# A change to a kernel

A Trainium2 kernel in Tile. Each change is traced through the code before it is run; then its result is given, and at the end why.

## The inputs

From the reference program:

~~~python
D_MODEL = 1024
BATCH = 1
SEQ = 1024
DEPTH = 1
DEC_BATCH = 8
DEC_SEQ = 4
PAST_LEN = 8192
PAGE_SIZE = 128
MIX_WIDTH = D_MODEL
A_WIDTH = MIX_WIDTH // 2
B_WIDTH = MIX_WIDTH - A_WIDTH
A_HEAD_DIM = 128
A_KEY_DIM = 128
A_HEADS = A_WIDTH // A_HEAD_DIM
A_QK = A_HEADS * A_KEY_DIM
CONV_WIDTH = 31
CHUNK = 64
EPS = 1e-6
IN_WIDTH = A_QK + A_QK + A_WIDTH + A_WIDTH + 2 * B_WIDTH + B_WIDTH
kernel_name = "hymba_hgrn2_conformer_conv_step"
_drawn_inputs = setup_inputs
def setup_inputs(seed: int = 0) -> dict:
    key = jax.random.key(seed)
    ks = jax.random.split(key, 16)
    f32 = jnp.float32
    return {
        "x_prompt": jax.random.normal(ks[0], (BATCH, SEQ, D_MODEL), f32),
        "x_sample": jax.random.normal(ks[1], (DEC_BATCH, DEC_SEQ, D_MODEL), f32),
        "state_hgrn": 0.5 * jax.random.normal(ks[2], (DEPTH, DEC_BATCH, A_HEADS, A_KEY_DIM, A_HEAD_DIM), f32),
        "state_conv": 0.5 * jax.random.normal(ks[3], (DEPTH, DEC_BATCH, CONV_WIDTH - 1, B_WIDTH), f32),
        "norm_in_g": 1.0 + 0.05 * jax.random.normal(ks[4], (DEPTH, D_MODEL), f32),
        "w_in": jax.random.normal(ks[5], (DEPTH, D_MODEL, IN_WIDTH), f32) * D_MODEL ** -0.5,
        "lb_logits": 0.5 * jax.random.normal(ks[6], (DEPTH + 1, A_QK), f32),
        "hgrn_norm_g": 1.0 + 0.05 * jax.random.normal(ks[7], (DEPTH, A_HEAD_DIM), f32),
        "b_glu": 0.02 * jax.random.normal(ks[8], (DEPTH, 2 * B_WIDTH), f32),
        "conv_w": jax.random.normal(ks[9], (DEPTH, CONV_WIDTH, B_WIDTH), f32) * CONV_WIDTH ** -0.5,
        "conv_b": 0.02 * jax.random.normal(ks[10], (DEPTH, B_WIDTH), f32),
        "ln_g": 1.0 + 0.05 * jax.random.normal(ks[11], (DEPTH, B_WIDTH), f32),
        "ln_b": 0.02 * jax.random.normal(ks[12], (DEPTH, B_WIDTH), f32),
        "w_out": jax.random.normal(ks[13], (DEPTH, MIX_WIDTH, D_MODEL), f32) * MIX_WIDTH ** -0.5,
        "final_norm_g": 1.0 + 0.05 * jax.random.normal(ks[14], (D_MODEL,), f32),
    }
def setup_inputs(seed=0):
    import zlib
    import numpy as np
    out = dict(_drawn_inputs(seed))
    spreads = {}
    factors = {'hgrn_norm_g': 2.821, 'b_glu': 2.808, 'conv_b': 5.86, 'ln_g': 4.094, 'ln_b': 8.0}
    for name, (base, spread) in spreads.items():
        noise = np.random.default_rng([zlib.crc32(name.encode()), seed]).standard_normal(out[name].shape)
        drawn = base * np.exp(spread * noise) if base else spread * noise
        out[name] = __import__('jax').numpy.asarray(drawn.astype(out[name].dtype))
    for name, factor in factors.items():
        out[name] = (out[name] * factor).astype(out[name].dtype)
    return out
~~~

## The kernel

This version passes the check below. Parts that the changes do not touch are left out, as marked.

~~~python
import math
from contextlib import ExitStack
from functools import partial
import concourse.bass as bass
import concourse.tile as tile
from concourse import mybir
from concourse.masks import make_identity
F32 = mybir.dt.float32
BF16 = mybir.dt.bfloat16
F32R = mybir.dt.float32r
U8 = mybir.dt.uint8
I32 = mybir.dt.int32
AF = mybir.ActivationFunctionType
ALU = mybir.AluOpType
AX = mybir.AxisListType
P = 128
D = 1024
SEQ = 1024
NB = 8
NS = 4
ST = NB * NS
TOK = SEQ + ST
MB = 352
KO = 8
H = 4
CW = 31
PAD = CW - 1
UW = PAD + SEQ
UEND = UW + NB * (PAD + NS)
EPS = 1e-6
LB_MIN = 0.02
VPOS = 4
LEAD = 10.0
HU = 3
NWARM = 12
X1 = 2
LHP = 2000
HP = 3000
BQ, BF, BI, BZA, BGA, BGB, BZB = 0, 4, 8, 12, 16, 20, 24
C_HG = 0
C_BGLU = 1
C_CW = 9
C_CB = C_CW + 4 * CW
C_LNG = C_CB + 4
C_LNB = C_LNG + 4
C_LOG = C_LNB + 4
C_END = C_LOG + 8
LEVELS = (64, 32, 16, 8, 4, 2, 1)
NMASK = 2 + len(LEVELS)
class Clock:
    def __init__(self, eng, cost):
        self.eng, self.cost, self.ns = eng, cost, 0.0
    def __getattr__(self, name):
        f = getattr(self.eng, name)
        def g(*a, **k):
            self.ns += self.cost(name, a, k)
            return f(*a, **k)
        return g
def _free(ap):
    n = 1
    for d in ap.shape[1:]:
        n *= d
    return n
def _dve_ns(name, a, k):
    n = _free(a[0])
    return 90 + n / 0.96 * (2 if "scan" in name else 1)
def _pe_ns(name, a, k):
    rhs = k.get("rhs")
    n = _free(a[0])
    if rhs is None:
        return 109
    return max(107, n / 2.4) if rhs.dtype == F32R else max(60, 4 * n / 2.4)
def emit(nc, tc, h, fast, flag_out=None):
    HW = 6 if fast else 5
    with ExitStack() as ctx:
        pool = ctx.enter_context(tc.tile_pool(name="sb%d" % fast, bufs=1))
        psp = ctx.enter_context(
            tc.tile_pool(name="ps%d" % fast, bufs=1, space=bass.MemoryType.PSUM)
        )
        def sb(shape, tag, bufs=1, dt=F32):
            return pool.tile(shape, dt, tag=tag, name=tag, bufs=bufs)
        def big(dt=F32, w=TOK):
            return pool.tile([P, 4, w], dt, tag="big", name="big", bufs=6)
        def bank(tag, bufs):
            return psp.tile([P, 512], F32, tag=tag, name=tag, bufs=bufs)
        def mmbank():
            return bank("mm", 4)
        def aux():
            return bank("aux", 2)
        S = nc.scalar
        V, T = Clock(nc.vector, _dve_ns), Clock(nc.tensor, _pe_ns)
        ident = sb([P, P], "ident")
        make_identity(nc, ident)
        eps = sb([P, 1], "eps")
        nc.vector.memset(eps, EPS)
        avgr = sb([P, P], "avg", dt=F32R)
        avg = avgr.bitcast(F32)
        av = sb([P, P], "st", 5)
        nc.vector.memset(av, 1.0 / P)
        nc.vector.tensor_copy(avgr, av)
        xT = [[big(F32R) for _ in range(2)] for _ in range(2)]
        wih = big(F32R, D).rearrange("p a (b n) -> p (a b) n", n=512)
        wil = []
        gin = sb([P, D], "u", 2)
        vt = sb([P, 8, 512], "vt")
        vs = sb([P, P], "vs")
        xsT = sb([P, KO, ST], "ho", 2)
        X = {"raw": 1, "u": 2, "wh": 2, "qkg": 5}
        XTAG = ("raw", "u", "wh", "wh", "raw", "qkg", "u", "wh", "qkg")
        def load_x(tb):
            n = P if tb < 8 else ST
            xr = sb([P, D], XTAG[tb], X[XTAG[tb]])
            src = h["xp"][tb * P : (tb + 1) * P, :] if tb < 8 else h["xs"]
            nc.sync.dma_start(xr[0:n, :], src)
            return xr, n
        def prep_x(tb, xr, n):
            sq = sb([P, 1], "ss", 4)
            junk = sb([P, D], "hw", HW, BF16)
            S.activation(junk[0:n, :], xr[0:n, :], AF.Square, accum_out=sq[0:n, :])
            S.activation(sq[0:n, :], sq[0:n, :], AF.Ln, bias=eps[0:n, :], scale=1.0 / D)
            S.activation(sq[0:n, :], sq[0:n, :], AF.Exp, scale=-0.5)
            V.scalar_tensor_tensor(
                xr[0:n, :], xr[0:n, :], sq[0:n, :], gin[0:n, :], ALU.mult, ALU.mult
            )
            for hf in range(2):
                tp = aux() if hf else mmbank()
                for k in range(4):
                    ko = hf * 4 + k
                    T.transpose(
                        tp[:, k * n : (k + 1) * n],
                        xr[0:n, ko * P : (ko + 1) * P],
                        ident[0:n, 0:n],
                    )
                src = tp[:, 0 : 4 * n].rearrange("p (k t) -> p k t", t=n)
                hi = xT[0][hf][:, :, tb * P : tb * P + n]
                S.copy(hi, src)
                if tb == 8:
                    S.copy(xsT[:, 4 * hf : 4 * hf + 4, :], src)
                V.tensor_tensor(
                    xT[1][hf][:, :, tb * P : tb * P + n], src, hi.bitcast(F32), ALU.subtract
                )
        def v_block(tb):
            ps = bank(("ops", "ptps")[tb % 2], 1)
            i = 0
            for ko in range(KO):
                for a, b in ((0, 0), (0, 1), (1, 0)):
                    T.matmul(
                        ps,
                        lhsT=xT[a][ko // 4][:, ko % 4, tb * P : (tb + 1) * P],
                        rhs=wih[:, ko, :] if b == 0 else wil[ko // 2][:, ko % 2, :],
                        start=(i == 0),
                        stop=(i == 23),
                    )
                    i += 1
            S.copy(vt[:, tb, :], ps)
        def col_tiles(ps, n, first, last, lhsT, w):
            for j in range(4):
                T.matmul(
                    ps[j * ST : (j + 1) * ST, 0:n],
                    lhsT=lhsT,
                    rhs=w(j),
                    start=first,
                    stop=last,
                    tile_position=(0, j * ST),
                )
        S.preload_act_table_set("natural_log_exp_and_others")
        warm = mmbank()
        for _ in range(NWARM):
            T.matmul(warm[:, 0:P], lhsT=avg, rhs=avg, start=True, stop=True)
        xs = {0: load_x(0)}
        nc.sync.dma_start(gin, h["gin"].partition_broadcast(P))
        wrs = []
        for j in range(4):
            wr = sb([P, 2, 512], "wraw" if j < 2 else "wl", 2)
            nc.sync.dma_start(wr, h["wi"][:, 2 * j : 2 * j + 2, :])
            wrs.append(wr)
            if j == X1:
                xs[1] = load_x(1)
        xs[8] = load_x(8)
        prep_x(0, *xs[0])
        for j in range(4):
            dst = wih[:, 2 * j : 2 * j + 2, :]
            S.copy(dst, wrs[j])
            wil.append(sb([P, 2, 512], "qkg", 5, F32R))
            V.tensor_tensor(wil[j], wrs[j], dst.bitcast(F32), ALU.subtract)
            if j == X1:
                prep_x(1, *xs[1])
        prep_x(8, *xs[8])
        vps = mmbank()
        for j in range(4):
            for k in range(2):
# ... lines 192 to 201 left out
        for tb in range(2, 8):
# ... lines 203 to 222 left out
        nc.gpsimd.memset(rsts, 1.0)
        nc.gpsimd.memset(rsts.rearrange("p (c t) -> p c t", t=NS)[:, :, 0:1], 0.0)
        pts = [sb([P, 2, P], "pt%d" % i) for i in range(2)]
        for t in pts:
            nc.gpsimd.memset(t, 0.0)
        qzs = [sb([P, NB * (ST + NS)], "qz%d" % i) for i in range(1)]
        for t in qzs:
            nc.gpsimd.memset(t, 0.0)
        bones = sb([P, P], "bones")
        nc.sync.dma_start(bones, h["bones"])
        ptss = sb([P, ST], "pts")
        nc.gpsimd.memset(ptss, 0.0)
# ... lines 235 to 239 left out
        lt = sb([P, 12], "lt")
        V.tensor_tensor(lt[:, 0:4], l0, l1, ALU.max)
        V.tensor_tensor(lt[:, 4:8], l0, lt[:, 0:4], ALU.subtract)
        V.tensor_tensor(lt[:, 8:12], l1, lt[:, 0:4], ALU.subtract)
# ... lines 244 to 251 left out
        wv4 = cols[:, C_CW : C_CW + 4 * CW].rearrange("p (c j) -> p c j", j=CW)
        V.tensor_tensor(
            wsum.rearrange("p (c j) -> p c j", j=15), wv4[:, :, 0:30:2], wv4[:, :, 1:30:2], ALU.add
        )
        V.tensor_tensor(
            cb2, cols[:, C_CB : C_CB + 4], cols[:, C_CB : C_CB + 4], ALU.add
        )
        def load_w(blk):
            with tc.high_priority(HP):
                wr = sb([P, KO, P], "wraw", 2)
                nc.sync.dma_start(wr, h["win"][blk])
                hi = sb([P, KO, P], "wh", 2, F32R)
                lo = sb([P, KO, P], "wl", 2, F32R)
                S.copy(hi, wr)
                V.tensor_tensor(lo, wr, hi.bitcast(F32), ALU.subtract)
            return hi, lo
        def after(ins, prev):
            tc.add_manual_dep(
                getattr(ins, "ins", ins),
                getattr(prev, "ins", prev).name,
                mybir.DependencyInfo(mybir.DependencyClass.NoSync, mybir.DependencyReason.DATA),
                reason="activation table sets in batches",
            )
        def lnexp_after(prev):
            after(S.preload_act_table_set("natural_log_exp_and_others"), prev)
        bg = []
        hq = []
        hdone = set()
        def step(q):
            while q:
                try:
                    next(q[0])
                    return
                except StopIteration:
                    q.pop(0)
        def drain(n=1):
            for _ in range(n):
                step(bg)
        def pump():
            for _ in range(HU):
                step(hq)
            while bg and V.ns < T.ns + LEAD * 1000:
                step(bg)
        def project(w, evac, ndrain, nbs=(2, 0, 1), more=()):
            pss = []
            for nb in range(3):
                ps = mmbank()
                i = 0
                for ko in range(KO):
                    for a, b in ((0, 0), (0, 1), (1, 0)):
                        T.matmul(
                            ps[:, 0:MB],
                            lhsT=w[b][:, ko, :],
                            rhs=xT[a][ko // 4][:, ko % 4, nb * MB : (nb + 1) * MB],
                            start=(i == 0),
                            stop=(i == 23),
                        )
                        i += 1
                pss.append(ps)
                if nb < 2 and ndrain:
                    pump()
            with tc.high_priority(HP):
                last = None
                for nb in nbs:
                    for ins in evac(nb, pss[nb][:, 0:MB]):
                        if last is not None:
                            after(ins, last)
                        last = ins
                for f in more:
                    ins = f()
                    after(ins, last)
                    last = ins
                if last is not None:
                    lnexp_after(last)
            if ndrain:
                pump()
        def act_into(dst, func, bias=0.0):
            def f(nb, ps):
                return [S.activation(dst[:, nb * MB : (nb + 1) * MB], ps, func, bias=bias)]
            return f
        cv = big()
        late = {}
        def hgrn(hd, q, k, g):
            vcols = slice(hd * P, (hd + 1) * P)
            rows = slice(hd * ST, (hd + 1) * ST)
            ptps = late["ptps"]
            st = None
            for hf in range(2):
                c0 = hf * 512
                gv = g[:, c0 : c0 + 512]
                qv = q[:, c0 : c0 + 512]
                kv = k[:, c0 : c0 + 512]
                def hw():
                    return sb([P, 512], "hw", HW)
                def rel(blk, idx, src=gv, n=512, mk=hw):
                    d = mk()
                    v = src.rearrange("p (c t) -> p c t", t=blk)
                    V.tensor_tensor(
                        d.rearrange("p (c t) -> p c t", t=blk),
                        v,
                        v[:, :, idx : idx + 1].to_broadcast([P, n // blk, blk]),
                        ALU.subtract,
                    )
                    return d
                def level(hs, src=gv, n=512, mk=hw, qq=qv, kk=kv):
                    blk = 2 * hs
                    d = rel(blk, hs - 1, src, n, mk)
                    d3 = d.rearrange("p (c t) -> p c t", t=blk)
                    q3 = qq.rearrange("p (c t) -> p c t", t=blk)
                    k3 = kk.rearrange("p (c t) -> p c t", t=blk)
                    l, r = slice(0, hs), slice(hs, blk)
                    S.activation(d3[:, :, l], d3[:, :, l], AF.Exp, scale=-1.0)
                    S.activation(d3[:, :, r], d3[:, :, r], AF.Exp)
                    V.tensor_tensor(d3[:, :, l], d3[:, :, l], k3[:, :, l], ALU.mult)
                    V.tensor_tensor(d3[:, :, r], d3[:, :, r], q3[:, :, r], ALU.mult)
                    return d
                def base(blk, idx, src=gv, n=512, mk=hw, qq=qv, kk=kv):
                    d = rel(blk, idx, src, n, mk)
                    kb = mk()
                    S.activation(kb, d, AF.Exp, scale=-1.0)
                    S.activation(d, d, AF.Exp)
                    V.tensor_tensor(kb, kb, kk, ALU.mult)
                    V.tensor_tensor(d, d, qq, ALU.mult)
                    return d, kb
                def masked(dst, src, m):
                    V.copy_predicated(dst, m, src)
                eg = sb([P, 4], "eg", 2)
                S.activation(eg, gv.rearrange("p (c t) -> p c t", t=P)[:, :, P - 1], AF.Exp)
                ki = hw()
                for c in range(4):
                    S.activation(
                        ki[:, c * P : (c + 1) * P],
                        gv[:, c * P : (c + 1) * P],
                        AF.Exp,
                        bias=gv[:, (c + 1) * P - 1 : (c + 1) * P],
                        scale=-1.0,
                    )
# ... lines 389 to 392 left out
                kT = sb([P, 512], "ho", 2)
# ... lines 394 to 503 left out
            def sm():
                return sb([P, ST], "sm", 8)
# ... lines 506 to 612 left out
            lo = sb([P, 512], "ho", 2, F32R)
            hi = sb([P, 512], "ho", 2, F32R)
# ... lines 615 to 626 left out
        def conv(c, u):
            y = cv[:, c, 0:SEQ]
            def tap(j):
                return cols[:, C_CW + c * CW + j : C_CW + c * CW + j + 1]
            us = u[:, UW:UEND].rearrange("p (b t) -> p b t", t=PAD + NS)
            wv = cols[:, C_CW + c * CW : C_CW + (c + 1) * CW]
            ys = cv[:, c, SEQ:TOK].rearrange("p (b t) -> p t b", t=NS)
            for t2 in range(0, NS, 2):
                pr = sb([P, 2, NB, CW], "cq", 2)
                for t in range(2):
                    V.tensor_tensor(
                        pr[:, t],
                        us[:, :, t2 + t : t2 + t + CW],
                        wv.unsqueeze(1).to_broadcast([P, NB, CW]),
                        ALU.mult,
                    )
                V.tensor_reduce(ys[:, t2 : t2 + 2], pr, axis=AX.X, op=ALU.add)
            V.tensor_scalar(
                cv[:, c, SEQ:TOK], cv[:, c, SEQ:TOK], cols[:, C_CB + c : C_CB + c + 1], None, ALU.add
            )
            yield
# ... lines 648 to 653 left out
            cb = cols[:, C_CB + c : C_CB + c + 1]
            S.activation(q0, uo[:, 15:527], AF.Identity, bias=cb, scale=tap(30))
            S.activation(q1, ue[:, 15:527], AF.Copy, scale=tap(29))
            yield
            for i in range(14, -1, -1):
                lo = 15 - i
                for acc, src, w in (
                    (q0[:, lo:], uo[:, 15 : 527 - lo], tap(2 * i)),
                    (q1[:, lo - 1 :], ue[:, 15 : 527 - lo + 1], tap(2 * i + 1)),
                ):
                    if i == 14 and acc.shape[-1] == 512:
                        continue
                    V.scalar_tensor_tensor(acc, src, w, acc, ALU.mult, ALU.add)
                    yield
            V.tensor_tensor(sm, ue[:, 15:527], sm, ALU.add)
            S.activation(r, sm, AF.Identity, bias=cb2[:, c : c + 1], scale=tap(30))
            V.tensor_tensor(r, r, q0, ALU.subtract)
            yield
            V.tensor_tensor(r[:, 1:], r[:, 1:], q1[:, 0:511], ALU.subtract)
            V.tensor_tensor(q0, q0, q1, ALU.add)
            yield
            for i in range(14, -1, -1):
                lo = 15 - i
                w2 = wsum[:, c * 15 + i : c * 15 + i + 1]
                V.scalar_tensor_tensor(
                    r[:, lo:], sm[:, 0 : 512 - lo], w2, r[:, lo:], ALU.mult, ALU.add
                )
                yield
        def glu_evac(u, func, bias):
            us = u[:, UW:UEND].rearrange("p (b t) -> p b t", t=PAD + NS)
            def f(nb, ps):
                n = min(MB, SEQ - nb * MB)
                parts = [(u[:, PAD + nb * MB : PAD + nb * MB + n], ps[:, 0:n])]
                if n < MB:
                    parts.append((us[:, :, PAD:], ps[:, n:MB].rearrange("p (b t) -> p b t", t=NS)))
                out = []
                for dst, src in parts:
                    if func is not None:
                        out.append(S.activation(dst, src, func, bias=bias))
                    else:
                        V.scalar_tensor_tensor(dst, src, bias, dst, ALU.add, ALU.mult)
                return out
            return f
        order = []
        ORD = "gb0 ga0 gb1 ga1 f0 q0 f1 q1 gb2 ga2 f2 q2 gb3 ga3 f3 q3"
        order = [(t[:-1], int(t[-1])) for t in ORD.split()]
        order += [("za", c) for c in range(4)] + [("zb", c) for c in range(4)]
        base_of = {"gb": BGB, "ga": BGA, "f": BF, "q": BQ, "za": BZA, "zb": BZB}
        ws = [load_w(base_of[order[0][0]] + order[0][1])]
        cur = {}
        def silu_tile():
            return sb([P, TOK], "qkg", 5)
        ln_state = {"done": []}
        def mean(ps, hi, lo):
            T.matmul(ps, lhsT=avgr, rhs=hi, start=True, stop=False)
            T.matmul(ps, lhsT=avgr, rhs=lo, start=False, stop=True)
        def ln_pre():
            s = sb([P, TOK], "qkg", 5)
            V.tensor_tensor(s, cv[:, 0, :], cv[:, 1, :], ALU.add)
            V.tensor_tensor(s, s, cv[:, 2, :], ALU.add)
            ln_state["s"] = s
        zb = []
        def ln_main():
            s = ln_state["s"]
            for nb in range(3):
                cs = slice(nb * MB, (nb + 1) * MB)
                with tc.high_priority(LHP):
                    V.tensor_tensor(s[:, cs], s[:, cs], cv[:, 3, cs], ALU.add)
                    mp = bank("ptps", 1)
                    hi, lo = (sb([P, MB], "cq", 2, F32R) for _ in range(2))
                    S.activation(hi, s[:, cs], AF.Copy, scale=0.25)
                    V.scalar_tensor_tensor(
                        lo, s[:, cs], 0.25, hi.bitcast(F32), ALU.mult, ALU.subtract
                    )
                    mean(mp[:, 0:MB], hi, lo)
                    V.tensor_tensor(
                        cv[:, :, cs],
                        cv[:, :, cs],
                        mp[:, 0:MB].unsqueeze(1).to_broadcast([P, 4, MB]),
                        ALU.subtract,
                    )
                    sq = sb([P, 4, MB], "u", 2)
                    S.activation(sq, cv[:, :, cs], AF.Square, scale=0.5)
                    V.tensor_tensor(sq[:, 0:2], sq[:, 0:2], sq[:, 2:4], ALU.add)
                    V.tensor_tensor(sq[:, 0], sq[:, 0], sq[:, 1], ALU.add)
                    vp = aux()
                    hi, lo = (sb([P, MB], "cq", 2, F32R) for _ in range(2))
                    S.copy(hi, sq[:, 0])
                    V.tensor_tensor(lo, sq[:, 0], hi.bitcast(F32), ALU.subtract)
                    mean(vp[:, 0:MB], hi, lo)
                    r = sq[:, 1]
                    S.activation(r, vp[:, 0:MB], AF.Ln, bias=eps)
                    S.activation(r, r, AF.Exp, scale=-0.5)
                    V.tensor_tensor(
                        cv[:, :, cs],
                        cv[:, :, cs],
                        r.unsqueeze(1).to_broadcast([P, 4, MB]),
                        ALU.mult,
                    )
                ln_state["done"].append(nb)
                yield
        def ln_silu(c, nb):
            cs = slice(nb * MB, (nb + 1) * MB)
            return S.activation(
                cv[:, c, cs],
                cv[:, c, cs],
                AF.Silu,
                bias=cols[:, C_LNB + c : C_LNB + c + 1],
                scale=cols[:, C_LNG + c : C_LNG + c + 1],
            )
        def ln_gate(nb, cs=range(4)):
            ts = slice(nb * MB, (nb + 1) * MB)
            for c in cs:
                V.tensor_tensor(cv[:, c, ts], cv[:, c, ts], zb[c][:, ts], ALU.mult)
        for i, (kind, c) in enumerate(order):
            if i == VPOS:
                t0 = T.ns
                for tb in range(8):
                    v_block(tb)
                T.ns = t0
                ptps = bank("ptps", 1)
                V.memset(ptps, 0.0)
                late["ptps"] = ptps
                mixa = late["mixa"] = big()
            if i + 1 < len(order):
                ws.append(load_w(base_of[order[i + 1][0]] + order[i + 1][1]))
            w = ws.pop(0)
            nd = 1
            if kind == "gb":
                u = sb([P, 4 * MB], "u", 2)
                nc.gpsimd.memset(u[:, 0:PAD], 0.0)
                nc.sync.dma_start(
                    u[:, UW:UEND].rearrange("p (b t) -> p b t", t=PAD + NS)[:, :, 0:PAD], h["sc"][c]
                )
                cur["u"] = u
                project(
                    w, glu_evac(u, AF.Sigmoid, cols[:, C_BGLU + 4 + c : C_BGLU + 5 + c]), nd
                )
            elif kind == "ga":
                u = cur["u"]
                project(w, glu_evac(u, None, cols[:, C_BGLU + c : C_BGLU + c + 1]), nd)
                nc.sync.dma_start(h["o_cp"][c], u[:, SEQ:UW])
                nc.sync.dma_start(
                    h["o_cs"][c],
                    u[:, UW:UEND].rearrange("p (b t) -> p b t", t=PAD + NS)[:, :, NS:],
                )
                bg.append(conv(c, u))
                if c == 3:
                    def lnp():
                        ln_pre()
                        yield
                    bg.insert(len(bg) - 1, lnp())
                    bg.append(ln_main())
            elif kind == "f":
                kt = sb([P, TOK], "qkg", 5)
                g = sb([P, TOK], "qkg", 5)
                project(w, act_into(kt, AF.Sigmoid), nd)
                S.activation(g, kt, AF.Ln, bias=lb[:, c : c + 1], scale=omlb[:, c : c + 1])
                S.activation(
                    kt, kt, AF.Identity, bias=omlb[:, c : c + 1], scale=nomlb[:, c : c + 1]
                )
                for hf in range(4):
                    gs = g[:, hf * 256 : hf * 256 + 256]
                    V.tensor_tensor_scan(gs, rst, gs, 0.0, ALU.mult, ALU.add)
                gs = g[:, SEQ:TOK]
                V.tensor_tensor_scan(gs, rsts, gs, 0.0, ALU.mult, ALU.add)
                cur["kt"], cur["g"] = kt, g
            elif kind == "q":
                q = sb([P, TOK], "qkg", 5)
                project(w, act_into(q, AF.Silu), nd)
                hq.append(hgrn(c, q, cur["kt"], cur["g"]))
            elif kind == "za":
                z = silu_tile()
                project(w, act_into(z, AF.Silu), nd)
                while c not in hdone:
                    step(hq)
                V.tensor_tensor(mixa[:, c, :], mixa[:, c, :], z, ALU.mult)
            else:
                z = silu_tile()
                zb.append(z)
                if c == 2:
                    while not ln_state["done"]:
                        step(bg)
                    n0 = len(ln_state["done"])
                    project(
                        w,
                        act_into(z, AF.Silu),
                        nd,
                        more=[partial(ln_silu, j, nb) for nb in range(n0) for j in range(4)],
                    )
                    for nb in range(n0):
                        ln_gate(nb, range(3))
                elif c == 3:
                    drain(1000)
                    project(
                        w,
                        act_into(z, AF.Silu),
                        0,
                        (0, 1, 2),
                        more=[partial(ln_silu, j, nb) for nb in range(n0, 3) for j in range(4)],
                    )
                    for nb in range(3):
                        ln_gate(nb, range(3, 4) if nb < n0 else range(4))
                else:
                    project(w, act_into(z, AF.Silu), nd)
            if kind == "ga" and c == 0:
                V.ns = T.ns
        if flag_out is not None:
            lmin = sb([P, 1], "lmin")
            V.tensor_reduce(lmin, lb, axis=AX.X, op=ALU.min)
            fp = aux()
            T.matmul(fp[0:1, 0:P], lhsT=lmin, rhs=ident, start=True, stop=True)
            fm = sb([1, 1], "fm")
            V.tensor_reduce(fm, fp[0:1, 0:P], axis=AX.X, op=ALU.min)
            V.tensor_scalar(flag_out, fm, LB_MIN, None, ALU.is_lt)
        wo = []
        hi0 = pool.tile([P, 4, D], F32R, tag="vt", name="vt", bufs=1)
        hi1 = lo1 = None
        for ko in range(KO):
            tag, bufs = ("raw", 1) if ko % 3 == 2 else ("wraw", 2)
            wr = sb([P, D], tag, bufs)
            nc.sync.dma_start(wr, h["wo"][:, ko, :])
            if ko < 4:
                hi = hi0[:, ko, :]
                los = [
                    sb([P, 512], *(("hw", HW) if ko < 3 else ("cq", 2)), F32R)
                    for _ in range(2 if fast or ko != 2 else 1)
                ]
                if len(los) < 2:
                    los.append(sb([P, 512], "qkg", 5, F32R))
            else:
                if ko == 4:
                    hi1 = big(F32R, D)
                    lo1 = big(F32R, D)
                hi = hi1[:, ko - 4, :]
                los = [lo1[:, ko - 4, 0:512], lo1[:, ko - 4, 512:D]]
            S.copy(hi, wr)
            if ko < 4:
                for j in range(2):
                    js = slice(512 * j, 512 * j + 512)
                    V.tensor_tensor(los[j], wr[:, js], hi[:, js].bitcast(F32), ALU.subtract)
            else:
                V.tensor_tensor(lo1[:, ko - 4, :], wr, hi.bitcast(F32), ALU.subtract)
            wo.append((hi, los))
        gfin = sb([P, D], "qkg", 5)
        nc.sync.dma_start(gfin, h["gfin"].partition_broadcast(P))
        def newton(y, v):
            V.scalar_tensor_tensor(v, y, y, v, ALU.mult, ALU.mult)
            V.tensor_scalar(v, v, -0.5, 1.5, ALU.mult, ALU.add)
            V.tensor_tensor(y, y, v, ALU.mult)
        def sample_out():
            ops_s = bank("ops", 1)
            for ko in range(KO):
                hi, los = wo[ko]
                m = (mixa if ko < 4 else cv)[:, ko % 4, SEQ:TOK]
                parts = (
                    lambda q: hi.bitcast(F32)[:, q * 256 : (q + 1) * 256],
                    lambda q: los[q // 2].bitcast(F32)[:, q % 2 * 256 : q % 2 * 256 + 256],
                )
                for i, w in enumerate(parts):
                    col_tiles(ops_s, 256, ko == 0 and i == 0, ko == KO - 1 and i == 1, m, w)
            ys = sb([P, 256], "ho", 2)
            nc.sync.dma_start(ys, h["xs4"])
            gs = sb([P, 256], "rst")
            nc.sync.dma_start(gs, h["gfin4"])
            V.tensor_tensor(ys, ops_s[:, 0:256], ys, ALU.add)
            sq = sb([P, 1], "ss", 4)
            junk = sb([P, 512], "ho", 2)
            S.activation(junk[:, 0:256], ys, AF.Square, accum_out=sq)
            sp = aux()
            T.matmul(sp[:, 0:1], lhsT=bones, rhs=sq, start=True, stop=True)
            sq = sb([P, 1], "ss", 4)
            v0 = sb([P, 1], "ss", 4)
# ... lines 927 to 931 left out
            nc.sync.dma_start(h["o_ys"], ys)
        def split_mix(tb):
            ts = slice(tb * P, (tb + 1) * P)
            hi = sb([P, KO, P], "wh", 2, F32R)
            lo = sb([P, KO, P], "wl", 2, F32R)
            for gi, m in enumerate((mixa, cv)):
                hv = hi[:, 4 * gi : 4 * gi + 4, :]
                S.copy(hv, m[:, :, ts])
                V.tensor_tensor(
                    lo[:, 4 * gi : 4 * gi + 4, :], m[:, :, ts], hv.bitcast(F32), ALU.subtract
                )
            return hi, lo
        def out_mm(ps, mix, half, ko):
            hi, lo = mix
            whi, wlo = wo[ko]
            for j, (a, w) in enumerate(
                ((hi, whi[:, half * 512 : half * 512 + 512]), (hi, wlo[half]),
                 (lo, whi[:, half * 512 : half * 512 + 512]))
            ):
                T.matmul(
                    ps,
                    lhsT=a[:, ko, :],
                    rhs=w,
                    start=(ko == 0 and j == 0),
                    stop=(ko == KO - 1 and j == 2),
                )
        xres = {}
        def finish(tb, pss):
            if tb % 4 == 0:
                xres["t"] = big(w=D)
                nc.sync.dma_start(
                    xres["t"], h["xp"][tb * P : (tb + 4) * P, :].rearrange("(b p) d -> p b d", p=P)
                )
            xr = xres["t"][:, tb % 4, :]
            y = sb([P, D], "qkg", 5)
            sqs = sb([P, 2], "ss2", 4)
            sq = sb([P, 1], "ss", 4)
            v0 = sb([P, 1], "ss", 4)
            for half in range(2):
                hs = slice(half * 512, half * 512 + 512)
                V.tensor_tensor(y[:, hs], pss[half], xr[:, hs], ALU.add)
                S.activation(xr[:, hs], y[:, hs], AF.Square, accum_out=sqs[:, half : half + 1])
                V.tensor_tensor(y[:, hs], y[:, hs], gfin[:, hs], ALU.mult)
                if half == 0:
                    V.tensor_scalar(v0, sqs[:, 0:1], 1.0 / D, EPS, ALU.mult, ALU.add)
            S.activation(sq, sqs[:, 1:2], AF.Ln, bias=v0, scale=1.0 / D)
            S.activation(sq, sq, AF.Exp, scale=-0.5)
            V.scalar_tensor_tensor(v0, sqs[:, 1:2], 1.0 / D, v0, ALU.mult, ALU.add)
            newton(sq, v0)
            for half in range(2):
                hs = slice(half * 512, half * 512 + 512)
                if half == 0:
                    S.activation(y[:, hs], y[:, hs], AF.Copy, scale=sq)
                else:
                    V.tensor_scalar(y[:, hs], y[:, hs], sq, None, ALU.mult)
                nc.sync.dma_start(h["o_yp"][tb * P : (tb + 1) * P, hs], y[:, hs])
        mixes = [split_mix(0), split_mix(1)]
        pss = [[mmbank(), mmbank()] for _ in range(2)]
        for kos in (range(4), range(4, KO)):
            for tb in range(2):
                for half in range(2):
                    for ko in kos:
                        out_mm(pss[tb][half], mixes[tb], half, ko)
        for tb in range(2):
            finish(tb, pss[tb])
        sample_out()
        for tb in range(2, 8):
            mix = split_mix(tb)
            ps = [mmbank(), mmbank()]
            for half in range(2):
                for ko in range(KO):
                    out_mm(ps[half], mix, half, ko)
            finish(tb, ps)
def program(nc, tc, h, fallback=True):
    with tc.tile_pool(name="flag", bufs=1) as fp:
        flag = fp.tile([1, 1], I32, name="flag")
        emit(nc, tc, h, True, flag)
        if fallback:
            slow = nc.values_load(flag[0:1, 0:1], min_val=0, max_val=1)
            with tc.If(slow > 0):
                emit(nc, tc, h, False)
def _layout(i):
# ... lines 1014 to 1016 left out
    def colv(v, n):
        return np.asarray(v).reshape(n, P).T
    def pk(m):
        return m.reshape(KO, P, -1).transpose(1, 0, 2)
    t = np.arange(P)
    masks = [t[:, None] <= t[None, :]]
    for hs in LEVELS:
        same = (t[:, None] // (2 * hs)) == (t[None, :] // (2 * hs))
        masks.append(same & (t[:, None] % (2 * hs) < hs) & (t[None, :] % (2 * hs) >= hs))
    masks.append(t[:, None] == t[None, :])
    masks = np.stack(masks, 1).astype(np.int32)
    smask = masks[:ST, :, :ST].copy()
    blk = (t[:ST, None] // NS) == (t[None, :ST] // NS)
    smask[:, 0, :] &= blk.astype(np.int32)
    smask = np.tile(smask, (4, 1, 1))
    bmask = ((t[:, None] % ST // NS) == np.arange(NB)[None, :]).astype(np.float32)
    bones = (t[:, None] % ST == t[None, :] % ST).astype(np.float32)
    xs = np.asarray(i["x_sample"]).reshape(ST, D)
    gfin = np.asarray(i["final_norm_g"]).reshape(D)
# ... lines 1036 to 1065 left out
_OUT = {
# ... lines 1067 to 1073 left out
def kernel(**inputs):
# ... lines 1075 to 1080 left out
    for name, a in arrays.items():
        h[name] = nc.dram_tensor(
            name, a.shape, mybir.dt.from_np(a.dtype), kind="ExternalInput"
        ).ap()
    for name, shape in _OUT.items():
        h[name] = nc.dram_tensor(name, shape, F32, kind="ExternalOutput").ap()
# ... lines 1087 to 1099 left out
~~~

## The check

Each version is built for the chip and then run in the instruction-level simulator with its race detector on. The run must end, and the outputs must be finite and agree with the reference within bounds. A version can fail by a data race, a semaphore race, a deadlock, NaN or inf, wrong values, a read of memory that it has not written, or a refusal by the build. The simulator fills memory that was never written with NaN and refuses most reads of bytes that still belong to an earlier tile. Tile gives a tile its slot at its first write; tiles of one tag take their slots in the order in which the code first writes them, while other ready work may be reordered; a deadlock over slots is found when the kernel is built.

## Change 1, to the kernel above

~~~diff
--- before.py
+++ after.py
@@ -21,6 +21,7 @@
 ST = NB * NS
 TOK = SEQ + ST
 MB = 352
+TB = 512
 KO = 8
 H = 4
 CW = 31
@@ -69,7 +70,7 @@
     n = _free(a[0])
     if rhs is None:
         return 109
-    return max(107, n / 2.4) if rhs.dtype == F32R else max(60, 4 * n / 2.4)
+    return max(107, n / 2.4 + 13) if rhs.dtype == F32R else max(60, 4 * n / 2.4 + 10)
 def emit(nc, tc, h, fast, flag_out=None):
     HW = 6 if fast else 5
     with ExitStack() as ctx:
@@ -79,12 +80,14 @@
         )
         def sb(shape, tag, bufs=1, dt=F32):
             return pool.tile(shape, dt, tag=tag, name=tag, bufs=bufs)
-        def big(dt=F32, w=TOK):
-            return pool.tile([P, 4, w], dt, tag="big", name="big", bufs=6)
+        def big(dt=F32, w=TOK, tag="big"):
+            return pool.tile([P, 4, w], dt, tag=tag, name=tag, bufs={"big": 2, "xt": 4}[tag])
         def bank(tag, bufs):
             return psp.tile([P, 512], F32, tag=tag, name=tag, bufs=bufs)
         def mmbank():
-            return bank("mm", 4)
+            return bank("mm", 3)
+        def smpbank():
+            return bank("smp", 1)
         def aux():
             return bank("aux", 2)
         S = nc.scalar
@@ -98,13 +101,16 @@
         av = sb([P, P], "st", 5)
         nc.vector.memset(av, 1.0 / P)
         nc.vector.tensor_copy(avgr, av)
-        xT = [[big(F32R) for _ in range(2)] for _ in range(2)]
+        xT = [
+            [big(F32R, SEQ, "xt") for _ in range(2)]
+            for _ in range(2)
+        ]
         wih = big(F32R, D).rearrange("p a (b n) -> p (a b) n", n=512)
         wil = []
         gin = sb([P, D], "u", 2)
         vt = sb([P, 8, 512], "vt")
         vs = sb([P, P], "vs")
-        xsT = sb([P, KO, ST], "ho", 2)
+        xsT = sb([P, KO, ST], "xsT")
         X = {"raw": 1, "u": 2, "wh": 2, "qkg": 5}
         XTAG = ("raw", "u", "wh", "wh", "raw", "qkg", "u", "wh", "qkg")
         def load_x(tb):
@@ -132,10 +138,11 @@
                         ident[0:n, 0:n],
                     )
                 src = tp[:, 0 : 4 * n].rearrange("p (k t) -> p k t", t=n)
+                if tb == 8:
+                    S.copy(xsT[:, 4 * hf : 4 * hf + 4, :], src)
+                    continue
                 hi = xT[0][hf][:, :, tb * P : tb * P + n]
                 S.copy(hi, src)
-                if tb == 8:
-                    S.copy(xsT[:, 4 * hf : 4 * hf + 4, :], src)
                 V.tensor_tensor(
                     xT[1][hf][:, :, tb * P : tb * P + n], src, hi.bitcast(F32), ALU.subtract
                 )
@@ -264,7 +271,7 @@
                 lo = sb([P, KO, P], "wl", 2, F32R)
                 S.copy(hi, wr)
                 V.tensor_tensor(lo, wr, hi.bitcast(F32), ALU.subtract)
-            return hi, lo
+            return hi, lo, wr
         def after(ins, prev):
             tc.add_manual_dep(
                 getattr(ins, "ins", ins),
@@ -278,7 +285,7 @@
         hq = []
         hdone = set()
         def step(q):
-            while q:
+            while q and not (q[0] is late.get("ln") and len(hdone) < H):
                 try:
                     next(q[0])
                     return
@@ -291,29 +298,52 @@
             for _ in range(HU):
                 step(hq)
             while bg and V.ns < T.ns + LEAD * 1000:
+                if bg[0] is late.get("ln") and len(hdone) < H:
+                    break
                 step(bg)
-        def project(w, evac, ndrain, nbs=(2, 0, 1), more=()):
+        def project(w, evac, ndrain, more=()):
             pss = []
-            for nb in range(3):
+            smp = smpbank()
+            for nb in range(2):
                 ps = mmbank()
                 i = 0
                 for ko in range(KO):
                     for a, b in ((0, 0), (0, 1), (1, 0)):
                         T.matmul(
-                            ps[:, 0:MB],
+                            ps,
                             lhsT=w[b][:, ko, :],
-                            rhs=xT[a][ko // 4][:, ko % 4, nb * MB : (nb + 1) * MB],
+                            rhs=xT[a][ko // 4][:, ko % 4, nb * TB : (nb + 1) * TB],
                             start=(i == 0),
                             stop=(i == 23),
                         )
                         i += 1
+                    if nb == 1 and ko == 3:
+                        T.matmul(
+                            smp[:, P : P + ST], lhsT=sps, rhs=bones[:, 0:ST], start=True, stop=True
+                        )
+                        if ndrain:
+                            pump()
                 pss.append(ps)
-                if nb < 2 and ndrain:
-                    pump()
+                if nb == 0:
+                    for ko in range(KO):
+                        j = ko % 4
+                        T.matmul(
+                            smp[j * ST : (j + 1) * ST, 0:P],
+                            lhsT=xsT[:, ko, :],
+                            rhs=w[2][:, ko, :],
+                            start=(ko < 4),
+                            stop=(ko >= 4),
+                            tile_position=(0, j * ST),
+                        )
+                    sps = sb([P, P], "sps", 2)
+                    S.copy(sps, smp[:, 0:P])
+                    if ndrain:
+                        pump()
+            pss.append(smp[:, P : P + ST])
             with tc.high_priority(HP):
                 last = None
-                for nb in nbs:
-                    for ins in evac(nb, pss[nb][:, 0:MB]):
+                for nb in range(3):
+                    for ins in evac(nb, pss[nb]):
                         if last is not None:
                             after(ins, last)
                         last = ins
@@ -327,7 +357,9 @@
                 pump()
         def act_into(dst, func, bias=0.0):
             def f(nb, ps):
-                return [S.activation(dst[:, nb * MB : (nb + 1) * MB], ps, func, bias=bias)]
+                return [
+                    S.activation(dst[:, nb * TB : min(TOK, (nb + 1) * TB)], ps, func, bias=bias)
+                ]
             return f
         cv = big()
         late = {}
@@ -682,10 +714,10 @@
         def glu_evac(u, func, bias):
             us = u[:, UW:UEND].rearrange("p (b t) -> p b t", t=PAD + NS)
             def f(nb, ps):
-                n = min(MB, SEQ - nb * MB)
-                parts = [(u[:, PAD + nb * MB : PAD + nb * MB + n], ps[:, 0:n])]
-                if n < MB:
-                    parts.append((us[:, :, PAD:], ps[:, n:MB].rearrange("p (b t) -> p b t", t=NS)))
+                if nb < 2:
+                    parts = [(u[:, PAD + nb * TB : PAD + (nb + 1) * TB], ps)]
+                else:
+                    parts = [(us[:, :, PAD:], ps.rearrange("p (b t) -> p b t", t=NS))]
                 out = []
                 for dst, src in parts:
                     if func is not None:
@@ -803,7 +835,8 @@
                         ln_pre()
                         yield
                     bg.insert(len(bg) - 1, lnp())
-                    bg.append(ln_main())
+                    late["ln"] = ln_main()
+                    bg.append(late["ln"])
             elif kind == "f":
                 kt = sb([P, TOK], "qkg", 5)
                 g = sb([P, TOK], "qkg", 5)
@@ -849,7 +882,6 @@
                         w,
                         act_into(z, AF.Silu),
                         0,
-                        (0, 1, 2),
                         more=[partial(ln_silu, j, nb) for nb in range(n0, 3) for j in range(4)],
                     )
                     for nb in range(3):
@@ -986,7 +1018,7 @@
                     V.tensor_scalar(y[:, hs], y[:, hs], sq, None, ALU.mult)
                 nc.sync.dma_start(h["o_yp"][tb * P : (tb + 1) * P, hs], y[:, hs])
         mixes = [split_mix(0), split_mix(1)]
-        pss = [[mmbank(), mmbank()] for _ in range(2)]
+        pss = [[mmbank(), mmbank()], [mmbank(), smpbank()]]
         for kos in (range(4), range(4, KO)):
             for tb in range(2):
                 for half in range(2):
~~~

### Trace

1. The hunks, in order.
   - A constant `TB = 512` is added.
   - `_pe_ns` gains 13 or 10 ns per matmul, which touches only the `T.ns` count.
   - `big` takes a tag: "big" has 2 slots and "xt" has 4, where "big" had 6. "mm" goes from 4 banks to 3, and a new tag "smp" has 1.
   - The `xT` tiles become `[P, 4, SEQ]` in "xt". `xsT` moves from "ho" to its own tag.
   - `prep_x` skips the `xT` writes for tb 8.
   - `load_w` also returns `wr`.
   - `step` and `pump` hold `late["ln"]` until `hdone` has H entries.
   - `project` runs two blocks of 512 tokens plus a sample path through `smp`, a new tile `sps`, `bones`, `xsT` and `w[2]`. Its `nbs` argument goes.
   - `act_into` and `glu_evac` index by TB.
   - `late["ln"]` is set at ga3. The call for zb3 drops `(0, 1, 2)`.
   - The first output group uses three "mm" banks and `smpbank()`.

2. PSUM count. mm 3 + smp 1 + aux 2 + ops 1 + ptps 1 = 8 banks of 2 KiB per partition, which is what the Trainium skill's PSUM page gives. The old count was 4 + 2 + 1 + 1 = 8. It fits.

3. SBUF change in bytes per partition.
   - Before, "big" was 6 × 4 × 1056 × 4 = 101376.
   - After, it is 2 × 16896 + 4 × 16384 = 99328, a fall of 2048.
   - New are `xsT` at 8 × 32 × 4 = 1024 and `sps` at 2 × 512 = 1024, a rise of 2048.
   - The change is 0, and "ho" keeps its two slots, so space does not refuse the build.

4. `xT` without the sample columns. Prompt writes cover tb 0 to 7, columns 0 to 1023. `v_block` reads at most `8 * P` columns. `project` reads `nb * TB : (nb + 1) * TB` for nb 0 and 1, which is 0 to 1023. Every column read is written. For tb 8, `S.copy(xsT[...], src)` still runs for both halves before `continue`, so all 8 ko of `xsT` are written.

5. The sample matmuls. For ko 0 to 3, `start=(ko < 4)` opens quadrant j = ko at `smp[j * ST : (j + 1) * ST, 0:P]`; for ko 4 to 7 the same quadrant is added to. Does one start clear another group's bits? The Trainium skill's PSUM page states that the clearing covers the bank on the quadrants that the matmul writes, and each j owns one 32-partition quadrant, so the groups stay apart. `S.copy(sps, smp[:, 0:P])` reads all 128 partitions and is traced before nb 1.
   At nb 1, ko 3, the matmul with `lhsT=sps, rhs=bones[:, 0:ST]` writes columns 128 to 159 of the same bank with start. By then the partial sums are already in `sps`, and Tile orders the bank's read before that write. `bones` has 1 where p % 32 equals t, so out[c, t] sums the four quadrants of row t. The values are right, and both operands are fp32 in SBUF.

6. Evacuation shapes.
   - `pss` has `ps`, `ps` and `smp[:, P : P + ST]`, of widths 512, 512 and 32.
   - `act_into` at nb 2 writes 1024 to min(1056, 1536) = 1056, which is 32 wide.
   - `glu_evac` at nb 2 splits 32 into 8 by 4 against `us[:, :, PAD:]`, also 8 by 4.
   - At nb 1, `u` columns 542 to 1053 end at UW = 1054.
   
   These match.

7. Lifetime of `wr`. `ws.append(load_w(...))` for item i + 1 precedes `project` of item i, so two "wraw" tiles are live, which is the slot count. The tile of item i + 2 is written after item i's last reader has been traced. The slots suffice.

8. The hold on `ln_main`. Can `while not ln_state["done"]: step(bg)` spin while `step` returns nothing? At zb2 the four za items have passed, each with `while c not in hdone: step(hq)`, so `hdone` has 4 entries. The line that adds to it is left out, but the loop itself ends only when c is in it. The hold is therefore off and `step(bg)` advances. `drain(1000)` at zb3 is also after that.

9. The "big" tag with 2 slots. Which tiles still call `big` without a tag? In order of first write:
   - `wih`, by `S.copy(dst, wrs[j])`.
   - `cv = big()`, by the first conv.
   - `mixa = late["mixa"] = big()`, by hgrn.
   - `hi1 = big(F32R, D)` and `lo1 = big(F32R, D)`, at ko 4 of the `wo` loop.
   - `xres["t"] = big(w=D)`, at tb 0 and again at tb 4.
   
   That is seven tiles on two slots. The four `xT` tiles, whose slots `hi1`, `lo1` and `xres` could formerly inherit, now sit in "xt", and nothing later asks for "xt".

10. Slots by hand. `wih` takes slot 0 and `cv` slot 1. After the `v_block` loop at VPOS, `wih` has no reader left among the printed lines, so `mixa` takes slot 0. The fourth tile is `hi1`, first written by `S.copy(hi, wr)` at ko = 4, with `hi = hi1[:, 0, :]`. It needs the release of `cv` or of `mixa`.

11. When can `cv` or `mixa` be released? `split_mix(tb)` reads both with `S.copy(hv, m[:, :, ts])` for every tb up to 7, so neither is free before `split_mix(7)`. `split_mix` writes into "wh" and "wl", 2 slots each. `mixes` fills them for tb 0 and 1. `split_mix(2)` needs the tiles of tb 0 or of tb 1 released, and both are read by `out_mm` for ko 4 to 7, whose `whi, wlo = wo[ko]` are `hi1` and `lo1`. So `hi1` waits on `cv` or `mixa`, those wait on `split_mix(7)`, that waits on the `out_mm` of tb 0 or of tb 1, and either of those waits on `hi1`. This is a cycle.

12. A second cycle is tighter for `cv`. In `sample_out`, one matmul at ko 4 has lhsT = `cv[:, 0, SEQ:TOK]` and rhs from `hi1`. `cv` cannot be released before that instruction, and it needs `hi1` written. The scheduler may move ready work, but neither cycle has a member that is ready.

13. Could a left-out line give `hi1` a different slot? The call is printed, is not in the diff, and takes the default `tag="big"` with `bufs` looked up as 2. The left-out lines cannot shorten the printed reads of `cv` and `mixa`, so the cycle stands on printed lines alone.

14. Last output group: `[mmbank(), smpbank()]` makes four distinct banks, and the "smp" bank is free after the evacuation of zb3. No fault arises there.

15. Weighing. The projection change holds up at each place tested. The certain fault is the slot cycle at `hi1`, met on every schedule while Tile assigns slots, before any simulation. The forecast is that the build finds a deadlock over the "big" slots.

Verdict before the run: it deadlocks (chance of passing: 3 in 100).

### Result

The version deadlocked.

~~~text
DeadlockException: Deadlock detected!
Tile wh_4136 (needed by I-4138, InstTensorCopy from kernel.py::971) is waiting for a slot of tag 'wh' (without tag= or offset=, a tile's tag is its name) of pool 'sb1' (bufs=2); all of that tag's slots are held by wh_3895, wh_3901.
Tile big_3877 (needed by I-3879, InstTensorCopy from kernel.py::922) is waiting for a slot of tag 'big' (without tag= or offset=, a tile's tag is its name) of pool 'sb1' (bufs=2); all of that tag's slots are held by big_395, big_969.
Tile wraw_3889 (needed by I-3890, InstDMACopy from kernel.py::907) is waiting for a slot of tag 'wraw' (without tag= or offset=, a tile's tag is its name) of pool 'sb1' (bufs=2); all of that tag's slots are held by wraw_3875, wraw_3885.
If the tiles on a line above must be live at the same time, raise bufs= for their tag or give some of them another tag.
  line 1119, in kernel: with tile.TileContext(nc, schedule_with_timeline_sim=True) as tc:
~~~

## Trying a fix

Step 11 found this cycle: `big_3877` is `hi1`, waiting at line 922; the held `big_395` and `big_969` fit `cv` and `mixa`. `wh_4136` is `split_mix(2)`'s tile, and `wraw_3889` queues behind it all. The late tiles need the "xt" slots that `xT` vacates.

~~~diff
--- before.py
+++ after.py
@@ -916,6 +916,6 @@
             else:
                 if ko == 4:
-                    hi1 = big(F32R, D)
-                    lo1 = big(F32R, D)
+                    hi1 = big(F32R, D, "xt")
+                    lo1 = big(F32R, D, "xt")
                 hi = hi1[:, ko - 4, :]
                 los = [lo1[:, ko - 4, 0:512], lo1[:, ko - 4, 512:D]]
@@ -991,5 +991,5 @@
         def finish(tb, pss):
             if tb % 4 == 0:
-                xres["t"] = big(w=D)
+                xres["t"] = big(w=D, tag="xt")
                 nc.sync.dma_start(
                     xres["t"], h["xp"][tb * P : (tb + 4) * P, :].rearrange("(b p) d -> p b d", p=P)
~~~

`hi1`, `lo1` and the two `xres` tiles are four tiles on the four "xt" slots, free once the zb3 projection has read `xT`. D equals SEQ, so no slot grows. "big" keeps `wih`, `cv` and `mixa`, and `mixa` can inherit from `wih`. The remaining risk is a value or race fault in the sample path or a left-out reader of `xT`, hidden so far by the build failure. Chance of passing: 88 in 100.

The patched version passed the check.

The patched version passed, so the slot ring is gone; the patch was not run on a chip. It cures the fault for the check and adds no waits on "big": `hi1`, `lo1` and both `xres["t"]` tiles use the slots that the `xT` tiles leave. The new projection stays whole, and nothing of the change is given up. The two hunks were not tested apart. The value and race risks named in the forecast did not show.

## Why change 1 failed

The rule comes from the message: a tile waits while all its tag's slots are held, so a ring arises when their release waits on that same tile. Before the change, six "big" slots let `hi1`, `lo1` and `xres["t"]` inherit the slots of the four `xT` tiles, which are free after the last projection, with no wait for `split_mix`.

On a chip. The build stops while the instructions are being ordered, so no program exists and nothing reaches a chip.

The trace in hindsight. The forecast of a deadlock was right. Steps 9 to 11 decided it. The message names the ring's "big" and "wh" waits; the "wraw" wait was not foreseen but follows from the ring.

The byte sums in step 3 and the bank count in step 2 recount correctly. Step 12's second ring through `sample_out` is not named in the message; moving `hi1` and `lo1` removes it too.

Step 14 says "Last output group", but the banks it describes serve the first group, tb 0 and 1, as step 1 says. Its conclusion is unaffected.

The pass of the patched version, which leaves those lines unchanged, agrees with steps 4 to 8 on the new projection and with step 14 on the output banks. Step 1 is loose on `_pe_ns`: a matmul at or near the floor of 107 or 60 ns gains less or nothing, and `T.ns` also steers in `pump` how much of `bg` is traced at each place. The ring does not depend on this.

To carry over. When a shared tag's slots are cut, list every remaining call of the helper, including those far below that rely on its default tag. Check for each in order of first write which held tiles could free a slot, and whether the release of every one of them waits on the new tile.
